# A change to a kernel

A Trainium2 kernel in raw Bass. Each change is traced through the code before it is run; then its result is given, and at the end why.

## The inputs

From the reference program:

~~~python
D_MODEL = 2048
BATCH = 1
SEQ = 256
DEPTH = 2
CHUNK = 64
Q_BLOCK = 128
ROPE_THETA = 10000.0
NORM_EPS = 1e-6
HEAD_NORM_EPS = 1e-5
NEG_INF = -1e30
N_EVEN = (DEPTH + 1) // 2
N_ODD = DEPTH // 2
A_WIDTH = D_MODEL // 2
A_HD = 64
A_HEADS = A_WIDTH // A_HD
A_KV = max(1, A_HEADS // 8)
A_GROUP = A_HEADS // A_KV
SWA_WINDOW = 128
SWA_CHUNKS = SWA_WINDOW // CHUNK
B_WIDTH = D_MODEL - A_WIDTH
B_HD = 128
B_HEADS = B_WIDTH // (2 * B_HD)
C_HEADS = 4
C_DK = D_MODEL // 2 // C_HEADS
C_DV = D_MODEL // C_HEADS
C_RANK = 16
GATE_TAU = 16.0
AB_SIZES = (A_HEADS * A_HD, A_KV * A_HD, A_KV * A_HD, A_WIDTH,
            B_HEADS * 2 * B_HD, B_HEADS * 2 * B_HD, B_WIDTH, B_WIDTH)
AB_IN = sum(AB_SIZES)
AB_MIX = A_WIDTH + B_WIDTH
C_SIZES = (C_HEADS * C_DK, C_HEADS * C_DK, C_HEADS * C_DV, C_HEADS * C_DV, C_RANK)
C_IN = sum(C_SIZES)
C_MIX = C_HEADS * C_DV
kernel_name = "chunk_causal_hybrid_swa_diff_gla"
_drawn_inputs = setup_inputs
def setup_inputs(seed: int = 0) -> dict:
    key = jax.random.key(seed)
    ks = jax.random.split(key, 17)
    f32 = jnp.float32
    nrm = lambda k, shape, s: jax.random.normal(k, shape, f32) * s
    return {
        "x": nrm(ks[0], (BATCH, SEQ, D_MODEL), 1.0),
        "norm_g": 1.0 + nrm(ks[1], (DEPTH, D_MODEL), 0.02),
        "final_g": 1.0 + nrm(ks[2], (D_MODEL,), 0.02),
        "ab_w_in": nrm(ks[3], (N_EVEN, D_MODEL, AB_IN), D_MODEL ** -0.5),
        "ab_w_out": nrm(ks[4], (N_EVEN, AB_MIX, D_MODEL), AB_MIX ** -0.5),
        "a_sinks": nrm(ks[5], (N_EVEN, A_HEADS), 0.5),
        "b_lq1": nrm(ks[6], (N_EVEN, B_HD), 0.1),
        "b_lk1": nrm(ks[7], (N_EVEN, B_HD), 0.1),
        "b_lq2": nrm(ks[8], (N_EVEN, B_HD), 0.1),
        "b_lk2": nrm(ks[9], (N_EVEN, B_HD), 0.1),
        "b_head_g": 1.0 + nrm(ks[10], (N_EVEN, 2 * B_HD), 0.02),
        "c_w_in": nrm(ks[11], (N_ODD, D_MODEL, C_IN), D_MODEL ** -0.5),
        "c_w_gate2": nrm(ks[12], (N_ODD, C_RANK, C_HEADS * C_DK), C_RANK ** -0.5),
        "c_gate_b": nrm(ks[13], (N_ODD, C_HEADS * C_DK), 0.1),
        "c_head_g": 1.0 + nrm(ks[14], (N_ODD, C_DV), 0.02),
        "c_w_out": nrm(ks[15], (N_ODD, C_MIX, D_MODEL), C_MIX ** -0.5),
    }
def setup_inputs(seed=0):
    import zlib
    import numpy as np
    out = dict(_drawn_inputs(seed))
    spreads = {}
    factors = {'final_g': 2.769, 'a_sinks': 8.0, 'b_lk2': 3.085, 'b_head_g': 6.511, 'c_head_g': 6.122}
    for name, (base, spread) in spreads.items():
        noise = np.random.default_rng([zlib.crc32(name.encode()), seed]).standard_normal(out[name].shape)
        drawn = base * np.exp(spread * noise) if base else spread * noise
        out[name] = __import__('jax').numpy.asarray(drawn.astype(out[name].dtype))
    for name, factor in factors.items():
        out[name] = (out[name] * factor).astype(out[name].dtype)
    return out
~~~

## The kernel

This version passes the check below. Parts that the changes do not touch are left out, as marked.

~~~python
import math
from contextlib import ExitStack
import numpy as np
import concourse.bass as bass
from concourse import mybir
F32 = mybir.dt.float32
F32R = mybir.dt.float32r
U32 = mybir.dt.uint32
ALU = mybir.AluOpType
ACT = mybir.ActivationFunctionType
AX_X = mybir.AxisListType.X
P = 128
D = 2048
S = 256
NT = S // P
KT = D // P
CHUNK = 64
A_HD, A_HEADS, A_KV = 64, 16, 2
A_GROUP = A_HEADS // A_KV
B_HD, B_HEADS = 128, 4
B_MAPS = 2 * B_HEADS
C_HEADS, C_DK, C_DV, C_RANK = 4, 256, 512, 16
C_DKS = C_HEADS * C_DK
# ... lines 24 to 28 left out
N = 512
HALVES = 8
UNITS = 4
SPLIT_RING = 4
AQ, AK = 0, A_HEADS * A_HD
AG = AK + 2 * A_KV * A_HD
BQ = AG + D // 2
# ... lines 36 to 46 stand in the diff
POS = {(k, c): p for p, (k, c, _, _, _) in enumerate(BLOCKS, 1)}
_widths = [("ident", P), ("cosA", NT * 32), ("sinA", NT * 32), ("cosB", NT * 64), ("sinB", NT * 64),
# ... lines 49 to 64 left out
    row = np.arange(P)[:, None]
# ... lines 66 to 71 left out
    same = row // CHUNK == col // CHUNK
# ... lines 73 to 77 left out
TASKS = []
def _plan():
    add = TASKS.append
    def tiles(tag, kts=range(KT)):
        for kt in kts:
# ... lines 83 to 94 left out
    for g in range(4):
        add((f"bkT{g}", "act"))
# ... lines 97 to 107 stand in the diff
    for t in range(NT):
        for c in range(2):
            add((f"z{t}{c}", "dve"))
    for name in ("cum0", "rev0", "far0", "cum1", "tail1"):
# ... lines 112 to 124 stand in the diff
        for t in range(NT):
            add((f"OC{h}{t}", "dve" if t else "act"))
    tiles("u")
_plan()
TASK = {name: k for k, (name, _) in enumerate(TASKS)}
# ... lines 130 to 135 stand in the diff
def freed(k):
    return TASKS[k][1], sum(e == TASKS[k][1] for _, e in TASKS[:k + 1])
class Steps:
    def __init__(self, eng, sem):
        self.eng, self.sem, self.n = eng, sem, 0
    def did(self, ins):
        ins.then_inc(self.sem, 1)
        self.n += 1
        return self.n
    def wait(self, n=None):
        self.eng.wait_ge(self.sem, self.n if n is None else n)
def build(nc, x, consts, gains, bhg, chg, final_g, w_ab_in, w_ab_out, w_c_in, w_c_out, sinks, lams,
          gate2, gate_b, out):
    W = {"ab_in": w_ab_in, "ab_out": w_ab_out, "c_in": w_c_in, "c_out": w_c_out}
    with ExitStack() as ctx:
        def sb(name, shape, dt=F32):
            return ctx.enter_context(nc.sbuf_tensor(name, shape, dt))
        def sem(name):
            return ctx.enter_context(nc.semaphore(name))
        xres = sb("xres", [P, NT, D])
# ... lines 156 to 167 left out
        tB = sb("tB", [P, N])
# ... lines 169 to 172 left out
        def area(at, *shape):
            a = arena[:, at:at + int(np.prod(shape))]
            if len(shape) == 1:
                return a
            names = "abcd"[:len(shape)]
            return a.rearrange(f"p ({' '.join(names)}) -> p {' '.join(names)}", **dict(zip(names[1:], shape[1:])))
        aq = area(0, NT, 1024)
        bqT = area(0, B_MAPS, S)
        bq = area(2048, NT, 1024)
        bk = area(4096, NT, 1024)
        pB = area(2048, B_MAPS, 384)
        bv = area(6144, NT, 1024)
# ... lines 185 to 197 stand in the diff
        v = area(0, NT, D)
        zs = area(4096, NT, C_DKS)
        gs = area(6144, NT, C_DKS)
# ... lines 201 to 204 left out
        qeT = area(4096, 8, S)
        keT = area(6144, 8, S)
        a0T = area(8192, 8, P)
        kkT = area(9216, 8, P)
        w1T = area(10240, 8, P)
        qe = area(11264, NT, C_DKS)
        ke = area(13312, NT, C_DKS)
        a0 = area(15360, C_DKS)
        k0 = area(16384, C_DKS)
        w1 = area(17408, C_DKS)
        att = area(11264, C_HEADS, 384)
# ... lines 216 to 221 stand in the diff
        mask = c_("mask")
        mask_a1 = mask.rearrange("p (g c) -> p g c", c=CHUNK)[:, 0:5:2, :]
        mask_t0 = mask[:, 3 * CHUNK:5 * CHUNK]
        mask_b1 = mask[:, CHUNK:5 * CHUNK]
        tri = c_("tri").bitcast(U32)
        at = [0]
# ... lines 228 to 237 left out
        mx_a, neg_a, sum_a, ex_a, r_a, es_a = (sm(NT, A_HEADS) for _ in range(6))
# ... lines 239 to 241 left out
        acc = [[ctx.enter_context(nc.psum_tensor(f"acc{p}{t}", [P, N], F32)) for t in range(NT)] for p in range(2)]
# ... lines 243 to 245 left out
        x_in = [sem(f"x_in{i}") for i in range(4)]
# ... lines 247 to 250 left out
        acc_free = sem("acc_free")
        task_ready = sem("task_ready")
        task_free = {"act": sem("task_free_act"), "dve": sem("task_free_dve")}
# ... lines 254 to 257 left out
        sig_done = sem("sig_done")
        gain_ready = sem("gain_ready")
        lam_summed, lam_exped = sem("lam_summed"), sem("lam_exped")
        max_ready = sem("max_ready")
        exp_a_done, exp_b_done = sem("exp_a_done"), sem("exp_b_done")
        w_ready = sem("w_ready")
# ... lines 264 to 270 stand in the diff
        factor_ready = sem("factor_ready")
        fin = [sem(f"fin{i}") for i in range(3)]
        stored = sem("stored")
        act_step, dve_step = sem("act_step"), sem("dve_step")
        block = ctx.enter_context(nc.Block())
        def width_of(p):
            return BLOCKS[p - 1][4]
        def wait_free(eng, name):
            who, n = freed(TASK[name])
            eng.wait_ge(task_free[who], n)
# ... lines 281 to 297 stand in the diff
                    load(matrix, b * N + col0, N, b + p0)
            ov = out.rearrange("o (t p) n -> (o p) t n", p=P)
            for i, (ts, cols) in enumerate(RESULT):
                sp.wait_ge(fin[i], NT if i == 2 else 1)
                sp.dma_start(ov[:, ts, cols], xres[:, ts, cols]).then_inc(stored, 16)
            sp.wait_ge(stored, 16 * len(RESULT))
        @block.gpsimd
        def _(pool):
# ... lines 306 to 310 left out
            for i in range(4):
                pool.dma_start(lam_in[:, i, :], lams[i].broadcast_to([P, B_HD])).then_inc(small_in, 16)
            for pad in (lrh, lrl):
                nc.gpsimd.memset(pad[:, KT * C_RANK:].bitcast(F32), 0.0).then_inc(lr_pad, 1)
            pool.wait_ge(task_ready, TASK[f"y{KT - 1}"] + 1)
            pool.dma_start(g2[0:C_RANK, :], gate2).then_inc(gate_in, 16)
# ... lines 317 to 323 stand in the diff
        @block.scalar
# ... lines 325 to 331 stand in the diff
                    if j % 2 == 0:
                        act.wait_ge(raw_in[j // 2], 16 * p)
                    if n >= SPLIT_RING:
# ... lines 335 to 341 stand in the diff
            def task(name):
                act.wait_ge(task_ready, TASK[name] + 1)
                return bank(name)
            def stationary(tag, g, kts):
                for kt in kts:
                    A(xTh[:, kt, :], task(f"{tag}{kt}")[:, 0:S], ACT.Copy, scale=gain[:, g, kt:kt + 1]).then_inc(xh_done, 1)
# ... lines 348 to 366 left out
            def copy_out(name, dst):
                A(dst, task(name)[:, :].rearrange("p (a b) -> p a b", b=dst.shape[2]), ACT.Copy).then_inc(task_free["act"], 1)
            exps = []
            for m in range(B_MAPS):
                for t in range(NT):
# ... lines 372 to 376 left out
                          accum_out=sum_b[:, t, m:m + 1]).then_inc(exp_b_done, 1)
                    exps.append(exp_b)
# ... lines 379 to 386 stand in the diff
            def head_norms(k, src, junk, width):
                out = []
                for h in range(4):
                    for t in range(NT):
                        def one(h=h, t=t):
                            if t == 0:
                                wait_free(act, f"O{k}{h}" if k == "B" else f"OC{h}1")
                            square("head", junk, src[:, t, h * width:(h + 1) * width], head[k][0][:, h, t:t + 1])
                        out.append(one)
# ... lines 396 to 412 stand in the diff
                elif kind == "r":
                    sigmoid(p, 1)
                elif kind in ("out0", "out1"):
                    n = sum(b[0] in ("out0", "out1") for b in BLOCKS[:p])
                    for t in range(NT):
                        act.wait_ge(*((acc_free, p + 1) if t else (tile_added, n)))
                        square("row", junkO, xres[:, t, c * N:(c + 1) * N], ssq[1 if kind == "out0" else 2][:, t, c:c + 1])
            def take_scores():
                copy_out("akT", akT)
                for name, dst in (("aqT", aqT), ("bqT", bqT), ("bkT", bkT)):
# ... lines 423 to 439 stand in the diff
                    b = task(f"{name}{c}")
                    for i, (d, scale) in enumerate(dst):
                        ins = A(d[0:rows, c * N:(c + 1) * N], b[0:rows, :], ACT.Exp, scale=scale)
                    ins.then_inc(task_free["act"], 1)
                for name, dst, rows in (("cum0", ((qe[:, 0, :], s), (ke[:, 0, :], -s)), P), ("rev0", ((a0, s),), P),
                                        ("far0", ((k0, s),), CHUNK), ("cum1", ((qe[:, 1, :], s), (ke[:, 1, :], -s)), P),
                                        ("tail1", ((w1, s),), P)):
                    for c in range(2):
# ... lines 448 to 469 stand in the diff
                act.wait_ge(x_in[i], 16)
            for t in range(NT):
# ... lines 472 to 481 stand in the diff
                    take_scores()
                if (kind, c) == ("bg", 0):
# ... lines 484 to 487 left out
                    sqrt(root, mean)
                if (kind, c) == ("v", 1):
# ... lines 490 to 502 stand in the diff
            after_block(NB)
            sqrt(root, mean)
            act.wait_ge(factor_ready, roots[0])
            ts, cols = RESULT[1]
            A(xres[:, 1, cols], xres[:, 1, cols], ACT.Copy, scale=rstd[2][:, 1:2]).then_inc(fin[1], 1)
        @block.vector
        def _(dve):
            V = nc.vector
            steps = Steps(dve, dve_step)
            def halves(p, js, extra=None):
                w = width_of(p)
                for j in js:
                    dve.wait_ge(hi_done, (p - 1) * HALVES + j + 1)
                    V.tensor_tensor(wl[:, j % SPLIT_RING, :, 0:w], raw[:, j // 2, 2 * (j % 2):2 * (j % 2) + 2, 0:w],
                                    wh[:, j % SPLIT_RING, :, 0:w].bitcast(F32), ALU.subtract).then_inc(lo_done, 1)
                    if extra:
                        extra.pop(0)()
                    if (p, j) in TILES_AFTER:
                        stationary(*TILES_AFTER[p, j])
            def task(name):
                dve.wait_ge(task_ready, TASK[name] + 1)
                return bank(name)
            def emptied(ins):
                ins.then_inc(task_free["dve"], 1)
            highs = [0]
            def stationary(tag, g, kts):
                for kt in kts:
                    b = task(f"{tag}{kt}")
                    highs[0] += 1
                    dve.wait_ge(xh_done, highs[0])
                    emptied(V.scalar_tensor_tensor(out=xTl[:, kt, :], in0=b[:, 0:S], scalar=gain[:, g, kt:kt + 1],
                                                   in1=xTh[:, kt, :].bitcast(F32), op0=ALU.mult, op1=ALU.subtract))
            def then(ins):
                steps.did(ins)
                steps.wait()
# ... lines 538 to 579 left out
            def after_block(p):
                kind, c, _, _, _ = BLOCKS[p - 1]
# ... lines 582 to 588 stand in the diff
                    for t in range(NT):
                        for dst, src in zip(table("A", t) + table("B", t), ("cosA", "sinA", "cosB", "sinB")):
# ... lines 591 to 605 stand in the diff
                    for t in range(NT):
                        cos, sin = table(name, t)
                        shape = dict(a=2, c=cos.shape[1])
                        ins = rotate(o[t][:, :].rearrange("p (n a c) -> p n a c", **shape),
# ... lines 610 to 635 left out
                elif kind in ("out0", "out1"):
                    for t in range(NT):
                        ins = V.tensor_tensor(xres[:, t, cols], o[t][:, :], xres[:, t, cols], ALU.add)
                        if t == 0:
                            ins.then_inc(tile_added, 1)
                elif kind == "v":
# ... lines 642 to 649 stand in the diff
                    late = slice(CHUNK, P)
                    ins = V.scalar_tensor_tensor(out=w1[late, cols], in0=o[1][late, :], scalar=rq[late, 1:2],
# ... lines 652 to 657 stand in the diff
                    steps.did(V.scalar_tensor_tensor(out=a0[:, cols], in0=o[0][:, :], scalar=rstd[1][:, 0:1],
# ... lines 659 to 663 left out
                ins.then_inc(acc_free, 1)
            def masked(name, out_, src, mask_, total):
                return V.tensor_tensor_reduce(out=out_, in0=src, in1=mask_, scale=1.0, scalar=-3.0e38, op0=ALU.add,
                                              op1=ALU.max, accum_out=total)
            def take_scores():
# ... lines 669 to 676 stand in the diff
                    steps.did(masked("B", pB[:, m, 0:P], b[:, 0:P], mask_t0, mx_b[:, 0, m:m + 1]))
                    emptied(masked("B", pB[:, m, P:384], b[:, P:384], mask_b1, mx_b[:, 1, m:m + 1]))
                steps.wait()
# ... lines 680 to 687 left out
            for h in range(B_HEADS):
                for t in range(NT):
                    def differ(h=h, t=t):
# ... lines 691 to 698 left out
                        V.scalar_tensor_tensor(out=pB[:, 2 * h, cols], in0=pB[:, 2 * h, cols], scalar=r_b[:, t, 2 * h:2 * h + 1],
# ... lines 700 to 734 stand in the diff
                    for c in range(2):
# ... lines 736 to 739 left out
                    V.scalar_tensor_tensor(out=gs[:, t, :], in0=zs[:, t, :], scalar=-1.0, in1=zs[:, t, :],
                                           op0=ALU.mult, op1=ALU.min).then_inc(nz_ready, 1)
            def log_sigmoid():
                for t in range(NT):
                    dve.wait_ge(ln_done, t + 1)
# ... lines 745 to 754 stand in the diff
                    for t in range(NT):
# ... lines 756 to 759 left out
            def final_gain(c):
                dve.wait_ge(fg_in, 16)
                dve.wait_ge(sq_done, NT * (1 + 4 + c + 1))
                cols = slice(c * N, (c + 1) * N)
# ... lines 764 to 772 stand in the diff
                dve.wait_ge(small_in, 8 * 16)
# ... lines 774 to 776 left out
                V.tensor_copy(gain[:, 3, :].rearrange("p (h k) -> p h k", k=4),
                              hg[:, 2:6].unsqueeze(1).broadcast_to([P, C_HEADS, 4])).then_inc(gain_ready, 1)
# ... lines 779 to 783 left out
                ins.then_inc(lam_summed, 1)
                dve.wait_ge(lam_exped, 1)
                then(V.tensor_tensor(lam, lam_exp[:, 0:1], lam_exp[:, 1:2], ALU.subtract))
                then(V.tensor_scalar(lam, lam, LAMBDA_INIT, None, ALU.add))
# ... lines 788 to 796 stand in the diff
                if (kind, c) == ("bg", 0):
# ... lines 798 to 810 left out
                if (kind, c) == ("r", 0):
# ... lines 812 to 818 stand in the diff
                    log_sigmoid()
# ... lines 820 to 830 left out
        def _(pe):
            MM = nc.tensor.matmul
            def half(p, j, par, w, tag):
# ... lines 834 to 843 left out
                ins.then_inc(half_used, 1)
            def one_block(p, par, tag, w=N, between=None):
                if not isinstance(p, int) or p > 1:
                    pe.wait_ge(acc_free, p - 1)
                for j in range(HALVES):
# ... lines 849 to 856 stand in the diff
            def blocks(kind, cs, tag, between=None):
                for c in cs:
                    p = POS[kind, c]
                    one_block(p, p % 2, tag, between=(between or {}).get(c))
            def begin(name):
                k = TASK[name]
                if k >= BANKS:
                    wait_free(pe, TASKS[k - BANKS][0])
                return bank(name)
            def done(ins):
                ins.then_inc(task_ready, 1)
            def turn(name, sources, rows=P):
                b = begin(name)
                for i, s in enumerate(sources):
                    ins = nc.tensor.transpose(b[:, i * rows:(i + 1) * rows], s, ident[0:rows, 0:rows])
                done(ins)
            def turns(tag, kts):
                for kt in kts:
                    c = kt // 4
                    if tag == "y" and kt < 8:
                        src, k = ya, kt
                        pe.wait_ge(pv_free, NT * A_KV)
                    elif tag == "y":
                        src, k = yb, kt - 8
                        pe.wait_ge(acc_free, POS["bg", c - 2] + 1)
                    elif tag == "h":
                        src, k = xres, kt
                        pe.wait_ge(acc_free, POS["out0", c] + 1)
                    elif tag == "u":
                        src, k = on, kt
                        pe.wait_ge(acc_free, POS["r", c] + 1)
                    else:
                        src, k = xres, kt
                        pe.wait_ge(x_in[c], 16)
                    turn(f"{tag}{kt}", [src[:, t, k * P:(k + 1) * P] for t in range(NT)])
            def change(tag, which):
                def job(i):
                    return lambda: turns(tag, (2 * i, 2 * i + 1))
# ... lines 895 to 904 stand in the diff
            def scores_a(h):
                b = begin(f"SA{h}")
                wait_free(pe, f"aqT{h // 4}")
                rows = slice(A_HD * (h % 2), A_HD * (h % 2) + A_HD)
# ... lines 909 to 931 left out
            pe.wait_ge(acc_free, POS["bv", 1] + 1)
            for h in range(B_HEADS):
                b = begin(f"OB{h}")
                wait_free(pe, f"PB{h}")
                slot, cols = pT[:, h % 4, :], slice(h * S, (h + 1) * S)
# ... lines 937 to 962 stand in the diff
            pe.wait_ge(lr_pad, 2)
# ... lines 964 to 977 left out
            pe.wait_ge(gate_ready, NT)
            for name, t, mat, rows in (("cum0", 0, "cum64", P), ("rev0", 0, "rev64", P), ("far0", 0, "rev128", CHUNK),
# ... lines 980 to 997 stand in the diff
                for t in range(NT):
                    first = t * P
# ... lines 1000 to 1043 left out
~~~

## The check

Each version is built for the chip and then run in the instruction-level simulator with its race detector on. The run must end, and the outputs must be finite and agree with the reference within bounds. A version can fail by a data race, a semaphore race, a deadlock, NaN or inf, wrong values, a read of memory that it has not written, or a refusal by the build. The simulator fills memory that was never written with NaN and refuses most reads of bytes that still belong to an earlier tile.

## Change 1, to the kernel above

~~~diff
--- before.py
+++ after.py
@@ -36,11 +36,11 @@
 BK, BV, BG = BQ + 1024, BQ + 2048, BQ + 3072
 CQ, CK, CV, CR = 0, C_DKS, 2 * C_DKS, 2 * C_DKS + C_HEADS * C_DV
 CLR = CR + C_HEADS * C_DV
-BLOCKS = [("kv", 0, "ab_in", AK, 2 * A_KV * A_HD)]
-BLOCKS += [(k, c, "ab_in", at + N * c, N) for k, at in (("aq", AQ), ("bq", BQ), ("bk", BK), ("ag", AG), ("bv", BV), ("bg", BG)) for c in range(2)]
+BLOCKS = [("aq", 0, "ab_in", AQ, N), ("kv", 0, "ab_in", AK, 2 * A_KV * A_HD), ("aq", 1, "ab_in", AQ + N, N)]
+BLOCKS += [(k, c, "ab_in", at + N * c, N) for k, at in (("bq", BQ), ("bk", BK), ("ag", AG), ("bv", BV), ("bg", BG)) for c in range(2)]
 BLOCKS += [("out0", c, "ab_out", N * c, N) for c in range(4)]
 BLOCKS += [("v", c, "c_in", CV + N * c, N) for c in range(4)]
-BLOCKS += [(k, c, "c_in", at + N * c, N) for k, at in (("q", CQ), ("k", CK)) for c in range(2)]
+BLOCKS += [(k, c, "c_in", at + N * c, N) for k, at in (("k", CK), ("q", CQ)) for c in range(2)]
 BLOCKS += [("r", c, "c_in", CR + N * c, N) for c in range(4)]
 BLOCKS += [("out1", c, "c_out", N * c, N) for c in range(4)]
 NB = len(BLOCKS)
@@ -97,11 +97,13 @@
     for m in range(B_MAPS):
         add((f"SB{m}", "dve"))
     for h in range(B_HEADS):
-        add((f"PB{h}", "dve"))
+        add((f"PB{h}", "act" if h % 2 else "dve"))
     for h in range(B_HEADS):
-        add((f"OB{h}", "act"))
-    for h in range(A_HEADS):
-        add((f"PA{h}", "act" if h % 2 else "dve"))
+        add((f"OB{h}", "dve" if h % 2 else "act"))
+    for i in range(A_HEADS // 2):
+        if i % 4 == 0:
+            add((f"PC{i // 4}", "act" if i else "dve"))
+        add((f"PA{i}", "dve" if i % 2 else "act"))
     tiles("y")
     tiles("h")
     add(("lr", "dve"))
@@ -112,13 +114,14 @@
         for c in range(2):
             add((f"{name}{c}", "act"))
     for g in range(4):
-        add((f"qeT{g}", "act"))
-    for g in range(4):
-        add((f"keT{g}", "dve" if g % 2 else "act"))
+        add((f"keT{g}", "act"))
     for g in range(2):
         add((f"a0T{g}", "act"))
-        add((f"w1T{g}", "dve"))
     add(("k0T", "act"))
+    for g in range(4):
+        add((f"qeT{g}", "dve"))
+    for g in range(2):
+        add((f"w1T{g}", "act"))
     for h in range(C_HEADS):
         add((f"SC{h}", "dve"))
     for h in range(C_HEADS):
@@ -130,6 +133,7 @@
 BANKS = 4
 TURN = [(0, i + 1) for i in range(6)] + [(1, 2), (1, 3)]
 TAKE = [(b + (j + 4) // HALVES, (j + 4) % HALVES) for b, j in TURN]
+EARLY = 3
 CHANGES = [("y", 1, POS["bg", 1]), ("h", 2, POS["out0", 3]), ("u", 3, POS["r", 3])]
 TILES_AFTER = {(last + b, j): (tag, g, (2 * i, 2 * i + 1)) for tag, g, last in CHANGES for i, (b, j) in enumerate(TAKE)}
 RESULT = [(slice(0, 1), slice(0, 3 * N)), (slice(1, 2), slice(0, 3 * N)), (slice(0, NT), slice(3 * N, D))]
@@ -185,13 +189,14 @@
         ya = area(8192, NT, 1024)
         aqT = area(10240, 8, S)
         bkT = area(10240, B_MAPS, S)
-        pT = area(10240, 4, 384)
+        pT = area(10240, 4, 512)
+        pC = [area(at, 4, P) for at in (5120, 5632)]
         pA = area(12288, A_HEADS, 320)
         yb = area(0, NT, 1024)
-        junkB = area(18304, S)
+        junkB = area(18432, S)
         akT = area(17408, A_KV, S)
-        av = area(17920, 3, P)
-        akr = area(18304, NT, A_KV, 2, A_HD)
+        av = area(17920, 4, P)
+        akr = area(16896, NT, A_KV, 2, A_HD)
         lam_in = area(6144, 4, B_HD)
         junk0 = area(12288, D)
         junkO = area(18304, N)
@@ -216,6 +221,9 @@
         on = area(12800, NT, D)
         junkC = area(16896, N)
         fg = area(4096, D)
+        def map_a(h, t):
+            cut = P if h % 2 == 0 else 320 - P
+            return pA[:, h, 0:cut] if t == h % 2 else pA[:, h, cut:320]
         def c_(name):
             return cst[:, CONST_AT[name][0]:CONST_AT[name][1]]
         ident = c_("ident")
@@ -264,7 +272,7 @@
         pt_used = sem("pt_used")
         pv_free = sem("pv_free")
         lr_pad, lr_hi, lr_split = sem("lr_pad"), sem("lr_hi"), sem("lr_split")
-        nz_ready, ln_done, gate_ready = sem("nz_ready"), sem("ln_done"), sem("gate_ready")
+        nz_ready, ez_done, ln_done, gate_ready = sem("nz_ready"), sem("ez_done"), sem("ln_done"), sem("gate_ready")
         ident_in, gain_in = sem("ident_in"), sem("gain_in")
         att_zero = sem("att_zero")
         tile_added = sem("tile_added")
@@ -281,17 +289,19 @@
         @block.sync
         def _(sp):
             xv = x.rearrange("o (t p) n -> (o p) t n", p=P)
-            for i in range(4):
-                sp.dma_start(xres[:, :, i * N:(i + 1) * N], xv[:, :, i * N:(i + 1) * N]).then_inc(x_in[i], 16)
             def load(matrix, first, width, p):
                 rows = W[matrix].rearrange("o (u k p) n -> (o p) u k n", p=P, k=4)
                 for u in range(UNITS):
-                    if not isinstance(p, int):
+                    if isinstance(p, int) and p == 1:
+                        sp.dma_start(xres[:, :, u * N:(u + 1) * N], xv[:, :, u * N:(u + 1) * N]).then_inc(x_in[u], 16)
+                    else:
                         sp.wait_ge(lo_done, (p - 2) * HALVES + (2 * u + 2))
                     cols = slice(first, first + width) if isinstance(first, int) else bass.ds(first, width)
                     sp.dma_start(raw[:, u, :, 0:width], rows[:, u, :, cols]).then_inc(raw_in[u], 16)
-            load("ab_in", AK, 2 * A_KV * A_HD, 1)
-            for kind, blocks in (("aq", 2), ("bq", 4), ("ag", 2), ("bv", 4), ("out0", 4), ("v", 4), ("q", 4), ("r", 4), ("out1", 4)):
+            load("ab_in", AQ, N, 1)
+            load("ab_in", AK, 2 * A_KV * A_HD, 2)
+            load("ab_in", AQ + N, N, 3)
+            for kind, blocks in (("bq", 4), ("ag", 2), ("bv", 4), ("out0", 4), ("v", 4), ("k", 2), ("q", 2), ("r", 4), ("out1", 4)):
                 p0 = POS[kind, 0]
                 _, _, matrix, col0, _ = BLOCKS[p0 - 1]
                 with sp.Fori(0, blocks) as b:
@@ -317,7 +327,7 @@
             pool.dma_start(gb, gate_b.broadcast_to([P, C_DKS])).then_inc(gate_in, 16)
             pool.dma_start(lrw.rearrange("p (k r) -> p k r", r=C_RANK),
                            w_c_in.rearrange("o (k p) n -> (o p) k n", p=P)[:, :, CLR:CLR + C_RANK]).then_inc(gate_in, 16)
-            pool.wait_ge(task_ready, TASK["keT0"] + 1)
+            pool.wait_ge(task_ready, TASK["w1T1"] + 1)
             nc.gpsimd.memset(att, 0.0).then_inc(att_zero, 1)
             pool.wait_ge(task_ready, TASK[f"SC{C_HEADS - 1}"] + 1)
             pool.dma_start(fg, final_g.broadcast_to([P, D])).then_inc(fg_in, 16)
@@ -325,7 +335,7 @@
         def _(act):
             A = nc.scalar.activation
             steps = Steps(act, act_step)
-            def halves(p, js, extra=None):
+            def halves(p, js, extra=None, each=4):
                 w = width_of(p)
                 for j in js:
                     n = (p - 1) * HALVES + j
@@ -335,7 +345,7 @@
                         act.wait_ge(half_used, n - SPLIT_RING + 1)
                     A(wh[:, j % SPLIT_RING, :, 0:w], raw[:, j // 2, 2 * (j % 2):2 * (j % 2) + 2, 0:w],
                       ACT.Copy).then_inc(hi_done, 1)
-                    for _ in range(min(4, len(extra or ()))):
+                    for _ in range(min(each, len(extra or ()))):
                         extra.pop(0)()
                     if (p, j) in TILES_AFTER:
                         stationary(*TILES_AFTER[p, j])
@@ -379,8 +389,7 @@
             for h in range(A_HEADS):
                 for t in range(NT):
                     def exp_a(h=h, t=t):
-                        cols = slice(0, P) if t == 0 else slice(P, 320)
-                        A(pA[:, h, cols], pA[:, h, cols], ACT.Exp, bias=neg_a[:, t, h:h + 1], scale=A_HD ** -0.5,
+                        A(map_a(h, t), map_a(h, t), ACT.Exp, bias=neg_a[:, t, h:h + 1], scale=A_HD ** -0.5,
                           accum_out=sum_a[:, t, h:h + 1]).then_inc(exp_a_done, 1)
                     exps.append(exp_a)
             exps.append(lambda: A(ex_a, es_a, ACT.Exp).then_inc(exp_a_done, 1))
@@ -396,17 +405,11 @@
                 return out
             norms_b = head_norms("B", yb, junkB, 2 * B_HD)
             norms_c = head_norms("C", on, junkC, C_DV)
-            def pt_out(name, n):
-                b = task(name)
-                if n >= 2 * B_HEADS:
-                    act.wait_ge(pt_used, n - 2 * B_HEADS + 1)
-                elif n >= B_HEADS:
-                    act.wait_ge(task_ready, TASK[f"OB{n - B_HEADS}"] + 1)
-                A(pT[:, n % 4, 0:S], b[:, 0:S], ACT.Copy)
-                A(pT[0:CHUNK, n % 4, S:384], b[0:CHUNK, S:384], ACT.Copy).then_inc(task_free["act"], 1)
+            def map_out(name, dst, w=N):
+                A(dst, task(name)[:, 0:w], ACT.Copy).then_inc(task_free["act"], 1)
             def after_block(p):
                 kind, c, _, _, _ = BLOCKS[p - 1]
-                if kind == "kv":
+                if p == 1:
                     sqrt(root, mean)
                 elif kind in ("ag", "bg"):
                     sigmoid(p, 0)
@@ -423,17 +426,21 @@
                     for g in range(4):
                         copy_out(f"{name}{g}", dst[:, 2 * g:2 * g + 2, :])
             def take_values():
-                for h in range(B_HEADS):
+                for h in (1, 3):
+                    map_out(f"PB{h}", pT[:, h, 0:384], 384)
+                for h in (0, 2):
                     copy_out(f"OB{h}", yb[:, :, h * S:(h + 1) * S])
-                for h in range(1, A_HEADS, 2):
-                    pt_out(f"PA{h}", B_HEADS + h)
-            def log_gates():
-                for t in range(NT):
-                    act.wait_ge(nz_ready, t + 1)
-                    steps.did(A(gs[:, t, :], gs[:, t, :], ACT.Exp))
-                for t in range(NT):
-                    steps.wait(steps.n - NT + 1 + t)
-                    A(gs[:, t, :], gs[:, t, :], ACT.Ln, bias=1.0).then_inc(ln_done, 1)
+                for i in range(0, A_HEADS // 2, 2):
+                    if i == 4:
+                        copy_out("PC1", pC[1])
+                    map_out(f"PA{i}", pT[:, i % 4, :])
+            def exp_gate(t):
+                act.wait_ge(nz_ready, t + 1)
+                A(gs[:, t, :], gs[:, t, :], ACT.Exp).then_inc(ez_done, 1)
+            def log_gate(t):
+                act.wait_ge(ez_done, t + 1)
+                A(gs[:, t, :], gs[:, t, :], ACT.Ln, bias=1.0).then_inc(ln_done, 1)
+            log_gates = [lambda f=f, t=t: f(t) for f in (exp_gate, log_gate) for t in range(NT)]
             def decays():
                 s = 1.0 / GATE_TAU
                 def exp(name, c, *dst, rows=P):
@@ -448,22 +455,20 @@
                         exp(name, c, *dst, rows=rows)
             def take_gla():
                 for g in range(4):
-                    copy_out(f"qeT{g}", qeT[:, 2 * g:2 * g + 2, :])
-                for g in (0, 2):
                     copy_out(f"keT{g}", keT[:, 2 * g:2 * g + 2, :])
                 for g in range(2):
                     b = task(f"a0T{g}")[:, :].rearrange("p (k c) -> p k c", c=P)
                     A(a0T[:, 4 * g:4 * g + 4, 0:CHUNK], b[:, :, 0:CHUNK], ACT.Copy)
                     A(kkT[:, 4 * g:4 * g + 4, CHUNK:P], b[:, :, CHUNK:P], ACT.Copy).then_inc(task_free["act"], 1)
-                A(kkT[:, :, 0:CHUNK], task("k0T")[:, :].rearrange("p (k c) -> p k c", c=CHUNK), ACT.Copy).then_inc(task_free["act"], 1)
+                copy_out("k0T", kkT[:, :, 0:CHUNK])
+                for g in range(2):
+                    copy_out(f"w1T{g}", w1T[:, 4 * g:4 * g + 4, :])
                 for h in range(C_HEADS):
                     A(on[:, 0, h * C_DV:(h + 1) * C_DV], task(f"OC{h}0")[:, :], ACT.Copy).then_inc(task_free["act"], 1)
             act.dma_start(cst[:, 0:P], consts[:, 0:P]).then_inc(ident_in, 16)
             act.dma_start(gain[:, 0, :], gains[0]).then_inc(gain_in, 16)
             act.wait_ge(gain_in, 16)
-            stationary("x", 0, range(4))
-            halves(1, (0, 1))
-            for j in range(2, HALVES):
+            for j in range(HALVES):
                 stationary("x", 0, (2 * j, 2 * j + 1))
                 halves(1, (j,))
             for i in range(4):
@@ -472,10 +477,10 @@
                 square("row", junk0, xres[:, t, :], ssq[0][:, t, 0:1])
             for p in range(2, NB + 1):
                 kind, c, _, _, _ = BLOCKS[p - 1]
-                extra = {"bv": exps, "bg": norms_b, "r": norms_c}.get(kind)
-                halves(p, range(4), extra if (kind, c) not in (("bv", 0), ("bg", 0), ("r", 0)) else None)
+                extra = {"bv": exps, "bg": norms_b, "r": norms_c}.get(kind, log_gates if (kind, c) == ("v", 3) else None)
+                halves(p, range(EARLY), extra if (kind, c) not in (("bv", 0), ("bg", 0), ("r", 0), ("v", 3)) else None)
                 after_block(p - 1)
-                if (kind, c) == ("aq", 0):
+                if (kind, c) == ("aq", 1):
                     act.wait_ge(lam_summed, 1)
                     A(lam_exp, lam_sum, ACT.Exp).then_inc(lam_exped, 1)
                 if (kind, c) == ("bv", 0):
@@ -490,13 +495,11 @@
                     act.wait_ge(gate_in, 48)
                     act.wait_ge(lr_pad, 1)
                     A(lrh[:, 0:KT * C_RANK], lrw, ACT.Copy).then_inc(lr_hi, 1)
-                if (kind, c) == ("v", 3):
-                    log_gates()
-                if (kind, c) == ("q", 0):
+                if (kind, c) == ("k", 0):
                     decays()
                 if (kind, c) == ("r", 0):
                     take_gla()
-                halves(p, range(4, 8), extra)
+                halves(p, range(EARLY, HALVES), extra, each=1 if kind == "v" else 4)
                 if (kind, c) in (("bg", 0), ("r", 0)):
                     k = "B" if kind == "bg" else "C"
                     sqrt(head[k][2], head[k][1])
@@ -582,7 +585,7 @@
                 cols = slice(c * N, (c + 1) * N)
                 dve.wait_ge(half_used, HALVES * p)
                 o = acc[p % 2]
-                if kind == "kv":
+                if p == 1:
                     dve.wait_ge(sq_done, NT)
                     row_norm(0)
                     dve.wait_ge(consts_in, 16)
@@ -591,15 +594,19 @@
                             half = dst.shape[1]
                             steps.did(V.tensor_scalar(dst, c_(src)[:, t * half:(t + 1) * half], rstd[0][:, t:t + 1], None, ALU.mult))
                     steps.wait()
+                if kind == "kv":
                     for t in range(NT):
                         cos, sin = table("A", t)
                         then(rotate(o[t][:, 0:P].rearrange("p (n a c) -> p n a c", n=A_KV, a=2),
                                     akr[:, t, :, 0, :].rearrange("p n (a c) -> p n a c", a=2), cos, sin))
                         steps.did(V.tensor_copy(akr[:, t, :, 1, :], akr[:, t, :, 0, :]))
-                    for rows, src, kt in ((slice(0, P), (0, slice(0, P)), 0), (slice(0, CHUNK), (0, slice(CHUNK, P)), 1),
-                                          (slice(CHUNK, P), (1, slice(0, CHUNK)), 1), (slice(0, CHUNK), (1, slice(CHUNK, P)), 2)):
+                    early, late = slice(0, CHUNK), slice(CHUNK, P)
+                    every = slice(0, P)
+                    places = [(every, (0, every), 0), (early, (0, late), 1), (late, (1, early), 1), (every, (1, every), 2),
+                              (early, (1, late), 3), (late, (0, late), 3)]
+                    for i, (rows, src, kt) in enumerate(places):
                         ins = V.tensor_scalar(av[rows, kt, :], o[src[0]][src[1], P:2 * P], rstd[0][src[1], src[0]:src[0] + 1], None, ALU.mult)
-                        if kt != 2:
+                        if i < len(places) - 1:
                             steps.did(ins)
                 elif kind in ("aq", "bq", "bk"):
                     name, dst = ("A", aq) if kind == "aq" else ("B", bq if kind == "bq" else bk)
@@ -642,8 +649,6 @@
                     for t in range(NT):
                         ins = V.tensor_scalar(v[:, t, cols], o[t][:, :], rstd[1][:, t:t + 1], None, ALU.mult)
                 elif kind == "q":
-                    if c == 0:
-                        wait_free(dve, "tail11")
                     for t in range(NT):
                         steps.did(V.scalar_tensor_tensor(out=qe[:, t, cols], in0=o[t][:, :], scalar=rq[:, t:t + 1],
                                                          in1=qe[:, t, cols], op0=ALU.mult, op1=ALU.mult))
@@ -652,6 +657,8 @@
                                                  in1=w1[late, cols], op0=ALU.mult, op1=ALU.mult)
                 elif kind == "k":
                     early = slice(0, CHUNK)
+                    if c == 0:
+                        wait_free(dve, "tail11")
                     for t in range(NT):
                         steps.did(V.scalar_tensor_tensor(out=ke[:, t, cols], in0=o[t][:, :], scalar=rstd[1][:, t:t + 1],
                                                          in1=ke[:, t, cols], op0=ALU.mult, op1=ALU.mult))
@@ -669,8 +676,8 @@
                 g3 = dict(c=CHUNK)
                 for h in range(A_HEADS):
                     b = task(f"SA{h}")
-                    steps.did(masked("A", pA[:, h, 0:P], b[:, 0:P], mask_t0, mx_a[:, 0, h:h + 1]))
-                    emptied(masked("A", pA[:, h, P:320].rearrange("p (g c) -> p g c", **g3),
+                    steps.did(masked("A", map_a(h, 0), b[:, 0:P], mask_t0, mx_a[:, 0, h:h + 1]))
+                    emptied(masked("A", map_a(h, 1).rearrange("p (g c) -> p g c", **g3),
                                    b[:, P:320].rearrange("p (g c) -> p g c", **g3), mask_a1, mx_a[:, 1, h:h + 1]))
                 for m in range(B_MAPS):
                     b = task(f"SB{m}")
@@ -700,35 +707,32 @@
                                                in1=tC[:, 0:w], op0=ALU.mult, op1=ALU.subtract).then_inc(w_ready, 1)
                         dve.wait_ge(w_ready, NT * h + t + 1)
                     jobs.append(differ)
-            def pt_out(name, n):
-                b = task(name)
-                if n >= 2 * B_HEADS:
-                    dve.wait_ge(pt_used, n - 2 * B_HEADS + 1)
-                elif n >= B_HEADS:
-                    dve.wait_ge(task_ready, TASK[f"OB{n - B_HEADS}"] + 1)
-                if n >= B_HEADS:
-                    V.tensor_copy(pT[:, n % 4, 0:S], b[:, 0:S])
-                    emptied(V.tensor_copy(pT[0:CHUNK, n % 4, S:384], b[0:CHUNK, S:384]))
-                else:
-                    emptied(V.tensor_copy(pT[:, n % 4, :], b[:, 0:384]))
+            def map_out(name, dst, w=N):
+                emptied(V.tensor_copy(dst, task(name)[:, 0:w]))
+            def outputs_a(g):
+                dve.wait_ge(pt_used, A_GROUP // 2 * (g + 1))
+                for t in range(NT):
+                    then(V.tensor_tensor(tB[:, :].rearrange("p (h d) -> p h d", d=A_HD),
+                                         acc[g][t][:, :].rearrange("p (h d) -> p h d", d=A_HD),
+                                         r_a[:, t, g * A_GROUP:(g + 1) * A_GROUP].unsqueeze(2).broadcast_to([P, A_GROUP, A_HD]),
+                                         ALU.mult))
+                    y = ya[:, t, g * N:(g + 1) * N]
+                    V.tensor_tensor(y, y, tB[:, :], ALU.mult).then_inc(pv_free, 1)
+                    dve.wait_ge(pv_free, NT * g + t + 1)
             def take_values():
-                for h in range(B_HEADS):
-                    pt_out(f"PB{h}", h)
-                for h in range(0, A_HEADS, 2):
-                    pt_out(f"PA{h}", B_HEADS + h)
+                for h in (0, 2):
+                    map_out(f"PB{h}", pT[:, h, 0:384], 384)
                 dve.wait_ge(exp_a_done, NT * A_HEADS + 1)
                 then(V.tensor_tensor(r_a, sum_a, ex_a, ALU.add))
                 then(V.reciprocal(r_a, r_a))
-                for g in range(A_KV):
-                    dve.wait_ge(pt_used, A_GROUP * (g + 1))
-                    for t in range(NT):
-                        then(V.tensor_tensor(tB[:, :].rearrange("p (h d) -> p h d", d=A_HD),
-                                             acc[g][t][:, :].rearrange("p (h d) -> p h d", d=A_HD),
-                                             r_a[:, t, g * A_GROUP:(g + 1) * A_GROUP].unsqueeze(2).broadcast_to([P, A_GROUP, A_HD]),
-                                             ALU.mult))
-                        y = ya[:, t, g * N:(g + 1) * N]
-                        V.tensor_tensor(y, y, tB[:, :], ALU.mult).then_inc(pv_free, 1)
-                        dve.wait_ge(pv_free, NT * g + t + 1)
+                for h in (1, 3):
+                    emptied(V.tensor_copy(yb[:, :, h * S:(h + 1) * S], task(f"OB{h}")[:, :].rearrange("p (t c) -> p t c", c=S)))
+                map_out("PC0", pC[0].rearrange("p a b -> p (a b)"))
+                for i in range(1, A_HEADS // 2, 2):
+                    map_out(f"PA{i}", pT[:, i % 4, :])
+                    if i == 5:
+                        outputs_a(0)
+                outputs_a(1)
             def take_gate_inputs():
                 dve.wait_ge(gate_in, 48)
                 for t in range(NT):
@@ -745,10 +749,8 @@
                     V.scalar_tensor_tensor(out=gs[:, t, :], in0=zs[:, t, :], scalar=0.0, in1=gs[:, t, :],
                                            op0=ALU.min, op1=ALU.subtract).then_inc(gate_ready, 1)
             def take_gla():
-                for g in (1, 3):
-                    emptied(V.tensor_copy(keT[:, 2 * g:2 * g + 2, :], task(f"keT{g}")[:, :].rearrange("p (k c) -> p k c", c=S)))
-                for g in range(2):
-                    emptied(V.tensor_copy(w1T[:, 4 * g:4 * g + 4, :], task(f"w1T{g}")[:, :].rearrange("p (k c) -> p k c", c=P)))
+                for g in range(4):
+                    emptied(V.tensor_copy(qeT[:, 2 * g:2 * g + 2, :], task(f"qeT{g}")[:, :].rearrange("p (k c) -> p k c", c=S)))
                 dve.wait_ge(att_zero, 1)
                 for h in range(C_HEADS):
                     b = task(f"SC{h}")
@@ -764,9 +766,7 @@
                 return V.tensor_tensor(xres[:, :, cols], xres[:, :, cols],
                                        fg[:, cols].unsqueeze(1).broadcast_to([P, NT, N]), ALU.mult)
             V.memset(small[:, 399:400], 0.0).then_inc(acc_free, 1)
-            stationary("x", 0, range(4))
-            halves(1, (0, 1))
-            for j in range(2, HALVES):
+            for j in range(HALVES):
                 stationary("x", 0, (2 * j, 2 * j + 1))
                 halves(1, (j,))
             def prepare():
@@ -788,9 +788,9 @@
             for p in range(2, NB + 1):
                 kind, c, _, _, _ = BLOCKS[p - 1]
                 extra = {("bv", 1): jobs, ("bg", 0): norms_b, ("r", 0): norms_c}.get((kind, c))
-                halves(p, range(4), extra if kind == "bv" else None)
+                halves(p, range(EARLY), extra if kind == "bv" else None)
                 after_block(p - 1)
-                if (kind, c) == ("aq", 0):
+                if (kind, c) == ("aq", 1):
                     prepare()
                 if (kind, c) == ("bv", 0):
                     take_scores()
@@ -812,7 +812,7 @@
                     take_gla()
                 if kind == "out1" and c >= 2:
                     steps.did(final_gain(c - 2))
-                halves(p, range(4, 8), extra if kind == "bv" else None)
+                halves(p, range(EARLY, HALVES), extra if kind == "bv" else None)
                 if extra and kind != "bv":
                     extra.pop(0)()
                 if (kind, c) == ("v", 3):
@@ -849,8 +849,8 @@
                     half(p, j, par, w, tag)
                     if between and j in between:
                         between[j]()
-            def pairs(kind, n, tag):
-                p0 = POS[kind, 0]
+            def pairs(kind, c, n, tag):
+                p0 = POS[kind, c]
                 with pe.Fori(0, n) as i:
                     for k in range(2):
                         one_block(i * 2 + (p0 + k), (p0 + k) % 2, tag)
@@ -895,10 +895,11 @@
                 return {j: job(i) for i, (b, j) in enumerate(TURN) if b == which}
             pe.wait_ge(ident_in, 16)
             turns("x", range(4))
-            one_block(1, 1, "x", width_of(1),
-                      {j: (lambda j=j: turns("x", (2 * j + 4, 2 * j + 5))) for j in range(6)})
+            one_block(1, 1, "x", between={j: (lambda j=j: turns("x", (2 * j + 4, 2 * j + 5))) for j in range(6)})
+            one_block(2, 0, "x", width_of(2))
             pe.wait_ge(consts_in, 16)
-            pairs("aq", 4, "x")
+            pairs("aq", 1, 3, "x")
+            blocks("ag", (1,), "x")
             turn("akT", [akr[:, t, g, :, :].rearrange("p a d -> p (a d)") for g in range(A_KV) for t in range(NT)])
             def turn_heads(name, g, src):
                 turn(f"{name}{g}", [src[:, t, h * P:(h + 1) * P] for h in (2 * g, 2 * g + 1) for t in range(NT)])
@@ -937,26 +938,34 @@
                 MM(b[:, 0:S], slot[:, 0:P], bv[:, 0, cols], start=True, stop=True)
                 MM(b[:, S:2 * S], slot[:, P:S], bv[:, 0, cols], start=True, stop=False)
                 done(MM(b[:, S:2 * S], slot[:, S:384], bv[:, 1, cols], start=False, stop=True))
-            def values_a(h):
-                wait_free(pe, f"PA{h}")
-                g, slot = h // A_GROUP, pT[:, (B_HEADS + h) % 4, :]
-                cols = slice((h % A_GROUP) * A_HD, (h % A_GROUP + 1) * A_HD)
+            def values_a(i):
+                wait_free(pe, f"PA{i}")
+                g = i // 4
+                wait_free(pe, f"PC{g}")
                 vals = av[:, :, g * A_HD:(g + 1) * A_HD]
-                MM(acc[g][0][:, cols], slot[:, 0:P], vals[:, 0, :], start=True, stop=True)
-                MM(acc[g][1][:, cols], slot[:, P:S], vals[:, 1, :], start=True, stop=False)
-                MM(acc[g][1][:, cols], slot[0:CHUNK, S:384], vals[0:CHUNK, 2, :], start=False, stop=True).then_inc(pt_used, 1)
+                for e in range(2):
+                    slot = pT[:, i % 4, e * S:(e + 1) * S]
+                    cols = slice((2 * i + e) % A_GROUP * A_HD, ((2 * i + e) % A_GROUP + 1) * A_HD)
+                    rows = slice(e * CHUNK, (e + 1) * CHUNK)
+                    t0, t1 = (slot[:, 0:P], slot[:, P:S]) if e == 0 else (slot[:, P:S], slot[:, 0:P])
+                    MM(acc[g][0][:, cols], t0, vals[:, 0, :], start=True, stop=True)
+                    MM(acc[g][1][:, cols], t1, vals[:, 1 + e, :], start=True, stop=False)
+                    ins = MM(acc[g][1][:, cols], pC[g][rows, i % 4, :], vals[rows, 3, :], start=False, stop=True)
+                ins.then_inc(pt_used, 1)
             pe.wait_ge(exp_a_done, NT * A_HEADS)
             ahead = 2
-            for h in range(A_HEADS + ahead):
-                if h < A_HEADS:
-                    b = begin(f"PA{h}")
-                    nc.tensor.transpose(b[:, 0:P], pA[:, h, 0:P], ident)
-                    nc.tensor.transpose(b[:, P:S], pA[:, h, P:S], ident)
-                    done(nc.tensor.transpose(b[0:CHUNK, S:384], pA[:, h, S:320], ident))
-                if h >= ahead:
-                    values_a(h - ahead)
+            pA2 = pA.rearrange("p (i e) c -> p i (e c)", e=2)
+            for i in range(A_HEADS // 2 + ahead):
+                if i < A_HEADS // 2:
+                    if i % 4 == 0:
+                        turn(f"PC{i // 4}", [pA2[:, k, S:S + P] for k in range(i, i + 4)])
+                    turn(f"PA{i}", [pA2[:, i, first:first + P] for first in (0, P, S + P, S + 2 * P)])
+                if i >= ahead:
+                    values_a(i - ahead)
+            pe.wait_ge(pv_free, NT)
+            blocks("bg", (0,), "x")
             pe.wait_ge(pv_free, NT * A_KV)
-            blocks("bg", range(2), "x", {1: change("y", 0)})
+            blocks("bg", (1,), "x", {1: change("y", 0)})
             blocks("out0", range(4), "y", {0: change("y", 1), 3: change("h", 0)})
             blocks("v", range(2), "h", {0: change("h", 1)})
             pe.wait_ge(lr_split, 1)
@@ -980,18 +989,20 @@
                                        ("cum1", 1, "cum64", P), ("tail1", 1, "tail", P)):
                 for c in range(2):
                     done(MM(begin(f"{name}{c}")[0:rows, :], c_(mat), gs[:, t, c * N:(c + 1) * N], start=True, stop=True))
-            pairs("q", 2, "h")
-            for g in range(4):
-                turn_heads("qeT", g, qe)
+            pairs("k", 0, 2, "h")
             pe.wait_ge(acc_free, POS["k", 1] + 1)
             for g in range(4):
                 turn_heads("keT", g, ke)
             for g in range(2):
-                for name, src in (("a0T", a0), ("w1T", w1)):
-                    turn(f"{name}{g}", [src[:, k * P:(k + 1) * P] for k in range(4 * g, 4 * g + 4)])
+                turn(f"a0T{g}", [a0[:, k * P:(k + 1) * P] for k in range(4 * g, 4 * g + 4)])
             turn("k0T", [k0[0:CHUNK, k * P:(k + 1) * P] for k in range(8)], rows=CHUNK)
+            pe.wait_ge(acc_free, POS["q", 1] + 1)
+            for g in range(4):
+                turn_heads("qeT", g, qe)
+            for g in range(2):
+                turn(f"w1T{g}", [w1[:, k * P:(k + 1) * P] for k in range(4 * g, 4 * g + 4)])
             wait_free(pe, "w1T1")
-            wait_free(pe, "k0T")
+            wait_free(pe, "qeT3")
             for h in range(C_HEADS):
                 b = begin(f"SC{h}")
                 ks = (2 * h, 2 * h + 1)
~~~

### Trace

1. Hunks in diff order.
- `BLOCKS`: aq0 takes position 1, kv 2, aq1 3; k blocks take 22 and 23, q blocks 24 and 25.
- `_plan`: new PB/OB owners, PA0..7 (pairs of heads), PC0/1, reordered keT/a0T/k0T/qeT/w1T.
- `EARLY = 3`.
- Arena: pT four slots of 512, pC at 5120 and 5632, junkB at 18432, av with four slots, akr at 16896; new `map_a`.
- `ez_done` is added.
- SP: x loads interleave with block 1, and the load groups change.
- Pool: the att memset waits for w1T1.
- ACT: `each`, `exp_a`, `map_out`, `take_values`, log gates as extras, `decays` at k0, `take_gla`, start loop.
- DVE: tables at p==1, av `places`, wait moved from q to k, `outputs_a`, `take_values`, `take_gla`, start loop.
- PE: block grouping, `values_a`, paired transposes, early bg0, new GLA order.

2. Do loads and blocks still match? SP issues 1, 2, 3, bq 4..7, ag 8..9, bv 10..13, out0 14..17, v 18..21, k 22..23, q 24..25, r 26..29, out1 30..33. PE runs 1, 2, then `pairs("aq", 1, 3, "x")` = 3..8, then ag1 = 9. In pairs the accumulator is `(p0 + k) % 2`, so p=3 uses acc[1] and p=4 acc[0]. `one_block(2, 0, "x", width_of(2))` has width 256 and waits acc_free 1, given by the memset. Block 3 waits 2, given after block 1 drains. The sequences agree.

3. Can the start stall? PE turns x0..x3, does half 0, then x4 waits for x0 to be freed. DVE does tiles 0,1 then half 0; ACT does the same. At j=7 tiles 14,15 were turned after half 5. No cycle appears. SP's block 1 loads never wait, and block 2 unit 0 waits lo_done 2.

4. aq0 now drains first: are its tables ready? `if p == 1:` runs row_norm and the tables, then `steps.wait()`, and the separate `if kind == "kv": ... elif kind in ("aq", ...)` still drains aq. ACT's `sqrt(root, mean)` is also keyed to p==1. `prepare()` moves to p=3 on both engines together; its printed lines serve gains and lambda, not rotation.

5. Arena spans. pT is 10240..12288 and pA 12288..17408. akT is 17408..17920, av 17920..18432, junkB 18432..18688. junkO already ended at 18816. akr, 16896..17408, lies under the last pA heads; DVE writes those only after `task("SA...")`, and PE issued the akT transpose earlier. MATMULs complete in program order as the Trainium skill's TensorE page states, so akr is already read. pC, 5120..6144, lies above pB (ends 5120) and below bv (starts 6144), over bk, whose transposes precede SB.

6. av contents. Slot 0: keys 0..127. Slot 1: 64..127 then 128..191. Slot 2: 128..255. Slot 3: early rows keys 192..255, late rows keys 64..127. All 128 rows of every slot are written. The sixth write carries acc_free, the first five `steps.did`.

7. Do the paired transposes meet the right keys? An even head holds t0 at 0:128 and t1 (keys 64..255) at 128:320. For an odd head cut=192: t1 at 0:192, t0 at 192:320. In the 640-wide pair, the PA sources start at 0 (even t0), 128 (even t1 keys 64..191), 384 (odd t1 keys 128..255), 512 (odd t0). PC takes 256:384: rows 0..63 are even keys 192..255, rows 64..127 odd keys 64..127. `vals[:, 1 + e, :]` gives slot 1 or 2, `vals[rows, 3, :]` the matching half. Values agree for both parities, and both operands of the short matmul start at the same partition, 0 or 64. The regrouping `(i e) c -> i (e c)` is contiguous because 320 is the row step.

8. Does the row-tile change collide in a bank? The short matmul for e=0 uses rows 0..63 and for e=1 rows 64..127, both into acc[g][1]. Between them stand two matmuls over all 128 rows, so the two row tiles are not adjacent streams. `start=True` clears bits of the bank, but each column group ends before the next starts there; acc[g][0] is another bank.

9. The removed pt_used/OB waits guarded pT slots. PA0..3 overwrite what OB0..3 read; their task_ready follows every OB on PE. PA4 overwrites slot 0: values_a(0) issues in trip 2, PA4 in trip 4. PA7 overwrites slot 3: values_a(3) issues in trip 5, PA7 in trip 7. `eng.wait_ge(task_ready, TASK[name] + 1)` covers the earlier reads through PE's in-order completion. pC has one region per g, so it is never reused here.

10. Task owners and bank waits. ACT code: PB1, PB3, OB0, OB2, PA0, PA2, PC1, PA4, PA6; plan order for "act" is the same. DVE: PB0, PB2, OB1, OB3, PC0, PA1, PA3, PA5, PA7, the same. Bank waits: PC0 on OB0, PA0 on OB1, PA3 on PC0, PC1 on PA0, PA7 on PC1. `outputs_a(0)` needs pt_used 4, from values_a(3) in trip 5, which needs only PA3, PC0 and PA5's bank (PA2, ACT). PA7 is not needed before it. No cycle.

11. `pe.wait_ge(pv_free, NT)` then bg0 (p=12, acc[0]). pv_free 2 means both reads of acc[0] are done; DVE then reads acc[1] only. bg1 waits for 4. Norms for odd OB wait task_free["dve"] through `wait_free`, which follows the new owner.

12. EARLY=3 against the fixed takes. TAKE ends (1,0),(1,1),(1,2),(1,6),(1,7). y12 is turned after half 2 of block 14 and needs acc_free 14, given after DVE half (14,2); that half needs half_used 103, and the drain 104, all issued before. Its bank needs y8, taken at (14,1). The h and u changes have the same shape. Exps pop 20 + 12 + 20 = 52 slots for 49 jobs; differ jobs get 3 + 5 = 8 slots in bv1.

13. Log gates: after (21,3) exp 0, then exp 1, ln 0, ln 1; five slots for four jobs, ln waits `ez_done`. The first nz_ready wait still stands after hi(21,3), where it stood before. The call site of take_gate_inputs is left out.

14. GLA. `wait_free(dve, "tail11")` moved to k0, which now drains first, and covers all decays. PE order keT, a0T, k0T, (acc_free 26) qeT, w1T equals the plan. ACT takes keT, a0T, k0T, w1T; DVE qeT. SC waits w1T1 (ACT's last) and qeT3 (DVE's last). att, 11264..12800, overlaps qe; the memset waits w1T1, later than every qe transpose. `copy_out("k0T", ...)` reshapes 512 as 8x64. DVE waits att_zero only after the qeT copies, so there is no cycle with pool.

15. Weighing: no fault was found in the printed lines. The riskiest new access is PA4's write into pT slot 0 with no pt_used wait; `task_ready` of PA4, raised after values_a(0), closes it. Residual risk lies in the omitted lines and the mixed row tiles. The forecast is a pass.

Verdict before the run: it passes the check (chance of passing: 83 in 100).

### Result

The version failed with a data race.

~~~text
PsumBankConflict: PSUM bank conflict (core 0): PE WRITE(acc01) and the earlier PE WRITE(acc01) both use PSUM bank 1, partitions 0-31, and nothing orders them: the earlier instruction is PE instruction #1231 and engine PE is only synchronized with PE instructions through #1220. PSUM collision: two Tensor Engine matmuls from different row tiles (stationary operands at SBUF partitions 0 and 64, tiling mode 64x128) write the same PSUM bank quadrant (partitions 0-127 and 0-127) without ordering. The PE array runs different row tiles of one tiling mode concurrently; on trn2 this is NRT error 1004 (PSUM_COLLISION) at 4 or more fp32 columns per matmul and silently wrong sums at 1-2 columns.
Prior Instruction I-3990 :  PE Matmult out=[dt.float32@acc01_set:[[512, 128], [1, 64]]] in=[dt.float32@arena_set+18304:[[18816, 64], [1, 64]], dt.float32@arena_set+5120:[[18816, 64], [1, 128]]] start_tensor_calc=False stop_tensor_calc=True tile_size=(64, 128) tile_position=(0, 0) 
Current Instruction I-3993 :  PE Matmult out=[dt.float32@acc01_set+64:[[512, 128], [1, 64]]] in=[dt.float32@arena_set+1222528:[[18816, 64], [1, 64]], dt.float32@arena_set+1209344:[[18816, 64], [1, 128]]] start_tensor_calc=False stop_tensor_calc=True tile_size=(64, 128) tile_position=(64, 0)  update:S[pt_used]++1
~~~

## Trying a fix

In `values_a`, the new `rows = slice(e * CHUNK, (e + 1) * CHUNK)` puts the short matmul on partitions 0-63 for `e=0` (I-3990) and 64-127 for `e=1` (I-3993). Both write `acc[g][1]`, here `acc01`, bank 1. Step 8 excused this because two full-row matmuls stand between them, but queue order does not order row tiles: PE knows its own completions only through #1220 when #1231 writes. The old kernel always used rows 0-63. The same slip recurs between trips: `e=1` of pair `i`, then `e=0` of pair `i + 1`. A repair must wait for each previous short matmul before issuing the next. Counting `pt_used` per head supplies that for both places; its only other printed wait, in `outputs_a`, then needs `A_GROUP` per group.

~~~diff
--- before.py
+++ after.py
@@ -711,5 +711,5 @@
                 emptied(V.tensor_copy(dst, task(name)[:, 0:w]))
             def outputs_a(g):
-                dve.wait_ge(pt_used, A_GROUP // 2 * (g + 1))
+                dve.wait_ge(pt_used, A_GROUP * (g + 1))
                 for t in range(NT):
                     then(V.tensor_tensor(tB[:, :].rearrange("p (h d) -> p h d", d=A_HD),
@@ -951,6 +951,7 @@
                     MM(acc[g][0][:, cols], t0, vals[:, 0, :], start=True, stop=True)
                     MM(acc[g][1][:, cols], t1, vals[:, 1 + e, :], start=True, stop=False)
-                    ins = MM(acc[g][1][:, cols], pC[g][rows, i % 4, :], vals[rows, 3, :], start=False, stop=True)
-                ins.then_inc(pt_used, 1)
+                    if 2 * i + e:
+                        pe.wait_ge(pt_used, 2 * i + e)
+                    MM(acc[g][1][:, cols], pC[g][rows, i % 4, :], vals[rows, 3, :], start=False, stop=True).then_inc(pt_used, 1)
             pe.wait_ge(exp_a_done, NT * A_HEADS)
             ahead = 2
~~~

Before the short matmul of head `2 * i + e`, that many short matmuls have finished, so the two row tiles never overlap in a bank, within a trip or across trips. The awaited increments come from earlier PE instructions, so no cycle arises. `outputs_a` waits for 8 and then 16, the increments of heads 0-7 and 0-15. The remaining risk is a second fault further on, in the reordered GLA part or against left-out lines, which the stopped run never reached. Chance of passing: 82 in 100.

The patched version passed the check.

The run confirms the order for the checker; the patched version was not run on a chip. The patch cures the fault and gives up PE's issuing a short matmul while an earlier one is unfinished. The wait for 8, before head 8, is more than needed: `acc[g][1]` is another bank there. "When #1231 writes" is false: the message gives #1231 to "the earlier instruction", the `e=0` matmul. "A repair must wait for each previous short matmul" is too strong: giving the two row tiles different banks would also keep them apart.

## Why change 1 failed

Different row tiles of one tiling mode may not write one PSUM bank at the same time, and software must keep them apart, as the Trainium skill's PSUM page states; PE's queue order is not enough. Before the change one row tile served every short matmul of `values_a`. Whether a chip would be harmed here was not run: 64 columns exceed the 4 at which error 1004 was measured, but two full-height matmuls stand between the two row tiles.

The trace in hindsight. Step 8 went wrong. It asked the right question and closed it with "two matmuls over all 128 rows, so the two row tiles are not adjacent streams". That full-height matmuls order the tiles was assumed. Looking for a wait between the short matmul at e=0 and the one at e=1 would have found none inside the loop. The remark about `start=True` concerned accumulation bits, not collisions.

Step 7 saw partitions 0 and 64 and judged only that both operands start alike. Comparing with the removed `slot[0:CHUNK, S:384]` would have shown the second row tile to be new.

Step 15 ranked the pT slot reuse as riskiest and left the row tiles as "residual risk". The patched version keeps that reuse without the removed waits of step 9, and it passed; its new waits on `pt_used` also come before the writes of PA4 to PA7, so for those the pass alone does not test the removal.

To carry over. When a change makes matmuls contract over part of the partitions, list each one's start partition and output bank; two different row tiles of one tiling mode that write one bank and quadrant need something to keep them apart, such as a wait or an explicit drain between them, one row tile for both or banks of their own, and full-height matmuls in between did not satisfy the checker.
